# A change to a kernel

A Trainium2 kernel in raw Bass. Each change is traced through the code before it is run; then its result is given, and at the end why.

## The inputs

From the reference program:

~~~python
D_MODEL = 1024
BATCH = 1
SEQ = 256
DEPTH = 2
DEC_BATCH = 1
DEC_SEQ = 32
PAST_LEN = 512
CHUNK = 64
HEAD_DIM = 64
A_HEADS = 4
IDX_HEADS = 8
IDX_DIM = 32
TOPK_MAX = 256
B_GROUPS = 4
B_CHUNK = 128
C_HEADS = 4
D_HEADS = 4
BRANCH_WIDTH = 4 * HEAD_DIM
N_BRANCH = 4
D_FF = 2816
CONV_W = 3
Q_BLOCK = 128
ROPE_THETA = 10000.0
EPS = 1e-6
F_BIAS_INIT = 2.0
IN_SIZES = (A_HEADS * HEAD_DIM, A_HEADS * HEAD_DIM, A_HEADS * HEAD_DIM,
            IDX_HEADS * IDX_DIM, IDX_DIM, IDX_HEADS,
            B_GROUPS * HEAD_DIM, B_GROUPS * HEAD_DIM,
            C_HEADS * HEAD_DIM, C_HEADS * HEAD_DIM, C_HEADS * HEAD_DIM, C_HEADS,
            D_HEADS * HEAD_DIM, D_HEADS * HEAD_DIM, D_HEADS * HEAD_DIM)
IN_COLS = sum(IN_SIZES)
kernel_name = 'hybrid_streaming_encoder_step'
~~~

The reference program's inputs, by name, type and shape:

~~~text
x_prompt: float32 [1, 256, 1024]
x_sample: float32 [1, 32, 1024]
cache_a_k: float32 [2, 1, 512, 4, 64]
cache_a_v: float32 [2, 1, 512, 4, 64]
cache_a_kidx: float32 [2, 1, 512, 32]
cache_c_k: float32 [2, 1, 512, 4, 64]
cache_c_v: float32 [2, 1, 512, 4, 64]
cache_c_logf: float32 [2, 1, 512, 4]
cache_d_k: float32 [2, 1, 512, 4, 64]
cache_d_v: float32 [2, 1, 512, 4, 64]
state_ffn_conv: float32 [2, 1, 2, 5632]
c_prompt: float32 [1, 1024]
c_sample: float32 [1, 1024]
norm1_g: float32 [2, 1024]
norm2_g: float32 [2, 1024]
w_mod: float32 [2, 1024, 6144]
b_mod: float32 [2, 6144]
w_in: float32 [2, 1024, 3116]
f_bias: float32 [2, 4]
lnv_g: float32 [2, 256]
lnv_b: float32 [2, 256]
w_spatial: float32 [2, 4, 128, 128]
b_spatial: float32 [2, 4, 128]
w_branch: float32 [2, 4, 256, 1024]
w_gate: float32 [2, 1024, 4096]
b_gate: float32 [2, 4096]
w_out: float32 [2, 1024, 1024]
w_up: float32 [2, 1024, 5632]
w_conv: float32 [2, 3, 5632]
b_conv: float32 [2, 5632]
w_down: float32 [2, 2816, 1024]
final_g: float32 [1024]
~~~

## The kernel

This version passes the check below. Parts that the changes do not touch are left out, as marked.

~~~python
from contextlib import ExitStack
import concourse.bass as bass
from concourse import mybir
F32 = mybir.dt.float32
F32R = mybir.dt.float32r
ALU = mybir.AluOpType
ACT = mybir.ActivationFunctionType
X = mybir.AxisListType.X
P = 128
DM = 1024
DEPTH = 2
TP, TS = 256, 32
T = TP + TS
PAST = 512
HD = 64
NH = 4
# ... lines 17 to 19 left out
KT = DM // P
FT = FF // P
# ... lines 22 to 36 left out
PIECE = 1024
# ... lines 38 to 42 left out
Q_IN, Q_GATE, Q_BRANCH, Q_OUT, Q_UP = 0, 26, 58, 66, 74
Q_DOWN = Q_UP + 2 * FT
# ... lines 45 to 47 left out
UP_CHUNKS = ((0, 2), (2, 5), (5, 8))
# ... lines 49 to 78 left out
def piece_at(slot):
    return slot if slot < NIN else CHUNK0[gate_no(slot - NIN)] // KT
# ... lines 81 to 96 left out
NSPLIT = Q_DOWN + KT * 3
NPIECE = NMOD + NSPLIT
RING = 4
AHEAD = 3
# ... lines 101 to 123 left out
CC = T + 2
GAP = 2 + TP
UPB, SILB, PRODB = 0, 4, 6
def encoder(nc, x_fm, mod_first, mod_vecs, c_fm, stream, vecs, consts, final_g, keys_t, vals, kidx_t, logf_past, w_sp_t,
            y_fm, o_proj, o_ki, o_vb, o_logf, o_conv):
    with ExitStack() as ctx:
        top = [0]
        def place(name, shape, dt, at=None):
# ... lines 132 to 135 left out
            off = top[0] if at is None else at
            if at is None:
# ... lines 138 to 143 left out
        whi, _, _ = place("whi", [P, RING, PIECE], F32R)
        wlo, _, _ = place("wlo", [P, RING, PIECE], F32R)
# ... lines 146 to 149 left out
        hh, _, _ = place("hh", [P, KT, CC], F32R)
        hl, _, _ = place("hl", [P, KT, CC], F32R)
        oh, _, _ = place("oh", [P, KT, CC], F32R)
        ol, _, _ = place("ol", [P, KT, CC], F32R)
# ... lines 154 to 163 left out
        fah, _, n = place("fah", [P, FT, CC], F32R, at=proj_at)
        fal, _, n2 = place("fal", [P, FT, CC], F32R, at=proj_at + n)
        hup, _, n3 = place("hup", [P, KT, CC], F32, at=proj_at + n + n2)
# ... lines 167 to 190 left out
        conv, _, _ = place("conv", [P, 4, CC], F32, at=kv_at)
# ... lines 192 to 209 left out
        ps = ctx.enter_context(nc.psum_tensor("ps", [P, 8, 512], F32))
# ... lines 211 to 234 left out
        hi_ready = signal("hi_ready", NSPLIT)
        lo_ready = signal("lo_ready", NSPLIT)
        piece_done = signal("piece_done", NSPLIT + 24)
# ... lines 238 to 244 left out
        x_scaled = signal("x_scaled", 2 * KT)
        h_scaled = signal("h_scaled", 2 * KT)
        hh_ready = signal("hh_ready", 2 * KT)
        hl_ready = signal("hl_ready", 2 * KT)
# ... lines 249 to 312 left out
        convolved = signal("convolved", 2 * FT)
# ... lines 314 to 320 left out
        start_at = {"lo_ready": 1, "piece_done": 1, "tail_stored": 1}
        start_at["squared"] = KT
        start_at["squares_added"] = KT
        start_at.update(mod_read=MOD_A_PAIRS, rows_taken=1, rows_turned=1, mod_ready=1)
        settled = sem("settled")
        def upto(l, signal, k=None):
            n = per_layer[signal.name]
            return l * n + ((n if k is None else k) + start_at.get(signal.name, 0))
        def taken(l, tiles):
            return l * TILES2 + (tiles + 1)
        def slot_for(l, piece):
            return (l * NSPLIT + piece) % RING
# ... lines 333 to 344 left out
        def split_at(n):
            return [q for q in range(AHEAD, Q_OUT + AHEAD) if max(done(q - RING), 0) == n]
        def branch_bank(n):
            return TURN0[n] % 2 if late(TILES[n]) < 0 else BR_BANKS[late(TILES[n]) % len(BR_BANKS)]
        def up_bank(j):
            return SILB + j if j < 2 else UPB + j
# ... lines 351 to 355 left out
        def _(sp):
# ... lines 357 to 366 left out
            for l in range(DEPTH):
                def load(pair, slot):
                    for j in range(2):
                        sp.dma_start(raw[:, slot + j, :], rounds[l, pair, j]).then_inc(raw_loaded[slot + j], 16)
                def load_piece(q):
                    slot = slot_for(l, q)
                    if l or q >= RING:
                        sp.wait_ge(lo_ready, upto(l, lo_ready, q - RING + 1))
                    for tile, a, e, c in parts_of(q):
                        o = raw[:, slot, c * P:(c + e - a) * P]
                        if tile[0] == "branch":
                            w = stream[l, NMOD + NIN + 4 * KT + 2 * BRANCHES[tile[1]] + tile[2] // 4]
                            n = tile[2] % 4 * P
                            sp.dma_start(o.rearrange("p (k n) -> p k n", n=P),
                                         w.rearrange("p (k n) -> p k n", k=2)[:, a:e, n:n + P]).then_inc(raw_loaded[slot], 16)
                        else:
                            w = stream[l, stream_of(q) if tile[0] == "piece" else NMOD + NIN + KT * BRANCHES[tile[1]] + tile[2]]
                            sp.dma_start(o, w[:, a * P:e * P]).then_inc(raw_loaded[slot], 16)
# ... lines 385 to 395 left out
                def split_rounds(a, b, at):
                    with sp.Fori(0, (b - a) // 2) as r:
                        for i in range(2):
                            sp.wait_ge(lo_ready, upto(l, lo_ready, r * 4 + 2 * (a + i) - 2))
                            load(r * 2 + at // 2 + a + i, slot_for(l, 2 * (a + i)))
# ... lines 401 to 448 left out
        def _(pool):
            for s in (*bank_free, lo_ready, piece_done, tail_stored):
                pool.sem_inc(s, 1)
            for l in range(DEPTH):
                def low(slot, q):
                    pool.wait_ge(hi_ready, upto(l, hi_ready, q + 1))
                    nc.gpsimd.tensor_tensor(wlo[:, slot, :], raw[:, slot, :], whi[:, slot, :].bitcast(F32),
                                                  ALU.subtract).then_inc(lo_ready, 1)
                def lows(a, b):
                    n = (b - a) // RING
                    if n:
                        with pool.Fori(0, n) as r:
                            for j in range(RING):
                                low(slot_for(l, a + j), r * RING + (a + j))
                    for q in range(a + n * RING, b):
                        low(slot_for(l, q), q)
                def norm_low(n, a=0, b=KT):
                    high, dst, src, w = (hh, hl, work, T) if n == 1 else (oh, ol, hup, CC)
                    for k in range(a, b):
                        pool.wait_ge(hh_ready, upto(l, hh_ready, (n - 1) * KT + k + 1))
                        nc.gpsimd.tensor_tensor(dst[:, k, 0:w], src[:, k, :], high[:, k, 0:w].bitcast(F32),
                                                ALU.subtract).then_inc(hl_ready, 1)
                def lows_and_norm(q, n, steps):
                    for pieces, a, b in steps:
                        lows(q, q + pieces)
                        q += pieces
                        norm_low(n, a, b)
                        pool.sem_inc(settled, 1)
                    return q
                if l == 0:
                    pool.wait_ge(hl_ready, upto(l, hl_ready, KT))
                    q = Q_IN + 2
# ... lines 481 to 487 stand in the diff
            mm = nc.tensor.matmul
            ident = cst[:, C_ID:C_ID + P]
            def turn(out, in_):
                k = in_.shape[0]
                return mm(out, in_, ident[0:k, 0:k], start=True, stop=True, is_transpose=True)
            def mod_quad(bank, j, half, pieces):
                for g in range(4):
                    at = 32 * (4 * half + g)
                    i = mm(ps[32 * g:32 * g + 32, bank, :], cpad[:, at + 30 - 2 * j:at + 62 - 2 * j],
                           pieces[g // 2][:, (g % 2) * 512:(g % 2 + 1) * 512], start=(j + half == 0), stop=True,
                           skip_group_check=True)
                i.then_inc(mod_read, 1)
            def mod_turn(bank, blocks, taken_rows):
                pe.wait_ge(rows_taken, taken_rows)
                for m in range(4):
                    i = mm(ps[:, bank, m * 32:m * 32 + 2 * blocks], mod_rows[:, m * P:(m + 1) * P],
                           sel[:, 0:2 * blocks], start=True, stop=True, skip_group_check=True)
                i.then_inc(rows_turned, 1)
            def sum_squares(l, n):
                pe.wait_ge(squares_added, upto(l, squares_added, (n - 1) * KT))
                mm(ps[:, 7, 0:T], cst[:, C_ONE:C_ONE + P], work[:, 0, :], start=True, stop=True).then_inc(sums_ready, 1)
            pe.wait_ge(c_sig, 1)
            for n in range(MOD_A_PAIRS):
                if n == 5:
                    pe.wait_ge(start_loaded, 16 * 2)
# ... lines 513 to 516 left out
            for l in range(DEPTH):
# ... lines 518 to 524 left out
                def product(out, slot, wcols, terms, ready=None, before=0):
                    n = len(terms)
                    for i, (k, high, low) in enumerate(terms):
                        if ready is not None:
                            pe.wait_ge(ready, upto(l, ready, before + i + 1))
                        a, b = k * P * wcols[0] + wcols[1] * P, k * P * wcols[0] + wcols[1] * P + P
                        mm(out, whi[:, slot, a:b], high, start=(i == 0 and wcols[2]), stop=False)
                        mm(out, whi[:, slot, a:b], low, start=False, stop=False)
                        last = mm(out, wlo[:, slot, a:b], high, start=False, stop=(i == n - 1 and wcols[3]))
                    return last
                h_terms = [(k, hh[:, k, 0:T], hl[:, k, 0:T]) for k in range(KT)]
                up_terms = [(k, oh[:, k, :], ol[:, k, :]) for k in range(KT)]
                merged_terms = [(k, oh[:, c, 0:T], ol[:, c, 0:T]) for k, c in enumerate(MERGED_AT)]
                u_terms = {1: [(k, oh[:, k, :], ol[:, k, :]) for k in range(KT)],
                           2: [(k, hh[:, k, :], hl[:, k, :]) for k in range(KT)]}
                def first_tile(out, slot, n):
                    product(out, slot, (1, 0, True, False), u_terms[n][0:4], ul_ready, (n - 2) * KT)
                    sum_squares(l, n)
                    return product(out, slot, (1, 0, False, True), u_terms[n][4:KT], ul_ready, (n - 2) * KT + 4)
                def mixer_tile(n, out, terms, ready=None):
                    for i, (high, low) in enumerate(terms):
                        q, c = divmod(CHUNK0[n] + i, KT)
                        if i == 0 or c == 0:
                            pe.wait_ge(lo_ready, upto(l, lo_ready, q + 1))
                        if ready is not None:
                            pe.wait_ge(ready, upto(l, ready, i + 1))
                        slot, w = slot_for(l, q), slice(c * P, (c + 1) * P)
                        mm(out, whi[:, slot, w], high, start=(i == 0), stop=False)
                        mm(out, whi[:, slot, w], low, start=False, stop=False)
                        last = mm(out, wlo[:, slot, w], high, start=False, stop=(i == len(terms) - 1))
                    last.then_inc(piece_done, 1)
# ... lines 556 to 625 left out
                def d_scores(j):
# ... lines 627 to 629 left out
                    pair = ((2, slice(0, 64)), (3, slice(64, P)))
# ... lines 631 to 653 left out
                def d_values(j):
                    pe.wait_ge(wt_ready, upto(l, wt_ready, 2 * j + 2))
                    pair = [(64 * b, b, slice((2 * j + b) * 64, (2 * j + b + 1) * 64)) for b in range(2)]
# ... lines 657 to 720 left out
                def values(n, u):
# ... lines 722 to 726 left out
                    for j in (u - 1,) if u in (1, 2) else range(2):
                        pair = []
                        for b in range(2):
                            r, h = 64 * b, 2 * j + b
                            pair.append((b, ps[r:r + 64, 6 + j, :], slice(h * 64, (h + 1) * 64), slice(h * TS, (h + 1) * TS)))
# ... lines 732 to 773 left out
                def branch_tile(q):
# ... lines 775 to 786 left out
                    mixer_tile(q, ps[:, branch_bank(q), 0:T],
                               [(oh[:, 2 * i + k, 0:T], ol[:, 2 * i + k, 0:T]) for k in range(2)])
                for q, tile in enumerate(TILES):
# ... lines 790 to 796 left out
                    if l == 0 and t == 0:
                        pe.wait_ge(lo_ready, upto(l, lo_ready, 2))
                        for b in range(2):
                            pe.wait_ge(bank_free[b], taken(l, 0))
                        for k, high, low in h_terms:
                            pe.wait_ge(hl_ready, upto(l, hl_ready, k + 1))
                            for b in range(2):
                                i = product(ps[:, b, 0:T], b, (1, 0, k == 0, k == KT - 1), [(k, high, low)])
                                if k == KT - 1:
                                    i.then_inc(piece_done, 1)
                        continue
                    if l and t < NI:
                        pe.wait_ge(lo_ready, upto(l, lo_ready, q + 1))
                        pe.wait_ge(bank_free[t % 2], taken(l, t // 2))
                        o = ps[:, t % 2, 0:CC]
                        if t == 0:
                            i = first_tile(o, slot_for(l, q), 1)
                        else:
                            i = product(o, slot_for(l, q), (1, 0, True, True), u_terms[1])
                        i.then_inc(piece_done, 1)
                    else:
                        pe.wait_ge(bank_free[TURN0[q] % 2], taken(l, TURN0[q] // 2))
                        mixer_tile(q, ps[:, TURN0[q] % 2, 0:T], [(hh[:, k, 0:T], hl[:, k, 0:T]) for k in range(KT)],
                                   hl_ready if l and t == NI else None)
# ... lines 821 to 889 left out
                        attend(1, t - 42, AQ, AK, AV)
                    for n in range(mod_pairs(l)):
                        if mod_step(n) == t:
                            mod_pair(n)
                    if t == mod_step(MOD_B_PAIRS - 1) + 1:
                        mod_turn(MOD_BANK, MOD_B_PAIRS // 2, upto(l, rows_taken, 1))
                    if t == mod_step(MOD_PAIRS - 1) + 1 and l + 1 < DEPTH:
                        mod_turn(MOD_BANK, MOD_A_PAIRS // 2, upto(l, rows_taken, 2))
                for m in range(KT):
                    t = OUT_TILE + m
                    pe.wait_ge(lo_ready, upto(l, lo_ready, Q_OUT + m + 1))
                    pe.wait_ge(bank_free[t % 2], taken(l, t // 2))
                    product(ps[:, t % 2, 0:T], slot_for(l, Q_OUT + m), (1, 0, True, True), merged_terms,
                            merged_l if m == 0 else None).then_inc(piece_done, 1)
                def up_piece(slot, q, bank, convolved_tiles, ready=None):
                    pe.wait_ge(lo_ready, upto(l, lo_ready, q + 1))
                    if convolved_tiles is not None:
                        pe.wait_ge(convolved, upto(l, convolved, convolved_tiles))
                    product(ps[:, bank, 2:2 + CC], slot, (1, 0, True, True), up_terms, ready, KT).then_inc(piece_done, 1)
                for j in range(NU):
                    pe.wait_ge(lo_ready, upto(l, lo_ready, Q_UP + j + 1))
                    o = ps[:, up_bank(j), 2:2 + CC]
                    if j == 0:
                        pe.wait_ge(pads_ready, upto(l, pads_ready, 1))
                        i = first_tile(o, slot_for(l, Q_UP), 2)
                    else:
# ... lines 916 to 937 stand in the diff
                pe.wait_ge(convolved, upto(l, convolved, 2 * FT - 2))
                pe.sem_inc(settled, 1)
                for m in range(KT):
                    k0 = 0
                    t = DOWN_TILE + m
                    pe.wait_ge(bank_free[t % 2], taken(l, t // 2))
                    for c in range(3):
                        n = 3 * m + c
                        pe.wait_ge(lo_ready, upto(l, lo_ready, Q_DOWN + n + 1))
                        if m == 0:
                            pe.wait_ge(fal_ready, upto(l, fal_ready, k0 + DOWN_SPLIT[c]))
                        terms = [(k, fah[:, k0 + k, :], fal[:, k0 + k, :]) for k in range(DOWN_SPLIT[c])]
                        product(ps[:, t % 2, 0:CC], slot_for(l, Q_DOWN + n), (1, 0, c == 0, c == 2), terms).then_inc(piece_done, 1)
                        k0 += DOWN_SPLIT[c]
            pe.wait_ge(squares_added, upto(DEPTH, squares_added, -1))
            mm(ps[:, 7, 0:T], cst[:, C_ONE:C_ONE + P], work[:, 0, :], start=True, stop=False)
            pe.wait_ge(squared, upto(DEPTH, squared, 0))
            mm(ps[:, 7, 0:T], cst[:, C_ONE:C_ONE + P], work[:, KT - 1, :], start=False, stop=True).then_inc(sums_ready, 1)
        @block.scalar
        def _(act):
            A = nc.scalar.activation
            eps = cst[:, C_EPS:C_EPS + 1]
            def exp_and_log():
                nc.scalar.preload_act_table_set("natural_log_exp_and_others")
            exp_and_log()
            act.wait_ge(c_loaded, 16)
# ... lines 964 to 969 left out
            for l in range(DEPTH):
# ... lines 971 to 974 left out
                def high(q):
                    slot = slot_for(l, q)
                    act.wait_ge(raw_loaded[slot], loaded(l, q))
                    if l or q >= RING:
                        act.wait_ge(piece_done, upto(l, piece_done, done(q - RING)))
                    else:
                        act.wait_ge(piece_done, upto(l, piece_done, 0))
                    A(whi[:, slot, :], raw[:, slot, :], ACT.Copy).then_inc(hi_ready, 1)
                def high_in_loop(r, q, k, step):
                    slot = slot_for(l, q)
                    act.wait_ge(raw_loaded[slot], loaded(l, q, r * (16 * step // RING)))
                    act.wait_ge(piece_done, upto(l, piece_done, r * step + k))
                    A(whi[:, slot, :], raw[:, slot, :], ACT.Copy).then_inc(hi_ready, 1)
                def split_pieces(a, b):
                    for q in range(a, b):
                        if q + AHEAD < NSPLIT + (AHEAD if l + 1 < DEPTH else 0):
                            high(q + AHEAD)
                def u_shift(n):
                    u = oh if n == 1 else hh
# ... lines 994 to 997 left out
                def u_high(n, m):
                    u = oh if n == 1 else hh
# ... lines 1000 to 1006 left out
                def norm_high(n, a, b):
                    h, src, w = (hh, work, T) if n == 1 else (oh, hup, CC)
                    for k in range(a, b):
                        act.wait_ge(h_scaled, upto(l, h_scaled, (n - 1) * KT + k + 1))
                        A(h[:, k, 0:w], src[:, k, :], ACT.Copy).then_inc(hh_ready, 1)
# ... lines 1012 to 1017 left out
                if l == 0:
                    root(1)
                    for q in range(AHEAD):
                        high(q)
                    norm_high(1, 0, KT)
                else:
                    high(AHEAD)
                    root(1)
                    high(AHEAD + 1)
                    for t in range(NI):
                        take_scaled(t)
                        if t + 2 < NI:
                            high(AHEAD + t + 2)
                        norm_high(1, *IN_CHUNKS[t])
                def take_proj(t, bank):
                    act.wait_ge(piece_done, upto(l, piece_done, t + 1))
                    A(proj[:, t, :], ps[:, bank, 0:T], ACT.Copy, scale=cst[:, C_QS + t:C_QS + t + 1]).then_inc(bank_free[bank], 1)
                def take_gate(q, b, m):
                    g, t = KT * b + m, TURN0[q]
                    act.wait_ge(piece_done, upto(l, piece_done, q + 1))
# ... lines 1038 to 1075 left out
                def take_out(j, t):
                    A(oh[:, t, 0:T], ps[:, 6 + j, 0:T], ACT.Copy).then_inc(oh_ready, 1)
# ... lines 1078 to 1127 left out
                def merged_high(m):
                    act.wait_ge(merged, upto(l, merged, m + 1))
                    A(oh[:, MERGED_AT[m], 0:T], ps[:, branch_bank(branch_no(KT * (NB - 1) + m)), 0:T], ACT.Copy).then_inc(merged_h, 1)
                for q, tile in enumerate(TILES):
                    if l == 0 or q >= NI:
                        for p in split_at(q):
                            high(p)
# ... lines 1135 to 1210 left out
                high(Q_OUT + AHEAD)
                act.wait_ge(merged_l, upto(l, merged_l))
                u_shift(2)
                for m in range(KT):
                    square(m, OUT_TILE + m)
                    u_high(2, m)
                    high(Q_OUT + m + 1 + AHEAD)
# ... lines 1218 to 1232 left out
                def up_tile(p, odd, g, r):
                    u = 2 * odd + g
                    at = (lambda base: bass.ds(p + base, 1)) if not isinstance(p, int) else \
                        (lambda base: slice(p + base, p + base + 1))
                    if g == 1 and (r is not None or p >= 2):
                        act.wait_ge(product_ready, upto(l, product_ready, p - 1))
                    if r is None:
                        act.wait_ge(up_shifted, upto(l, up_shifted, 2 * p + g + 1))
                    act.wait_ge(state_in, upto(l, state_in, p * 2 + (g + 1)))
                    bank = up_bank(u) if r is None and p == 0 else UPB + u
                    A(conv[:, u, :], ps[:, bank, 2:2 + CC], ACT.Identity, scale=vec[:, at(V_CONV + 2 * 2 * FT + g * FT)],
                      bias=vec[:, at(V_CB + g * FT)])
                    ends = ps[:, bank:bank + 1, TP:TP + 68].rearrange("p o (s c) -> p o s c", s=2)[:, :, :, 0:2]
                    A(tail[:, at(g * FT)], ends, ACT.Copy).then_inc(tap_ready, 1)
                    if r is not None:
                        q = Q_UP + 2 * odd + 4 + g + RING
                        high_in_loop(r, q, done(q - RING), RING)
                def silu(p, odd):
                    act.wait_ge(convolved, upto(l, convolved, p * 2 + 1))
                    if not isinstance(p, int) or p >= 2:
                        act.wait_ge(product_ready, upto(l, product_ready, p - 1))
                    A(ps[:, SILB + odd, 0:CC], conv[:, 2 * odd, :], ACT.Silu).then_inc(silued, 1)
                def product_high(p, odd):
                    act.wait_ge(product_ready, upto(l, product_ready, p + 1))
                    A(fah[:, bass.ds(p, 1), :] if not isinstance(p, int) else fah[:, p:p + 1, :],
                            ps[:, PRODB + odd:PRODB + odd + 1, 0:CC], ACT.Copy).then_inc(fah_ready, 1)
# ... lines 1259 to 1261 left out
                for j in range(3):
                    shift_up(j)
                    high(Q_UP + RING + j)
                    norm_high(2, *UP_CHUNKS[j])
# ... lines 1266 to 1269 left out
                high(Q_UP + RING + 3)
# ... lines 1271 to 1299 left out
        def _(dve):
# ... lines 1301 to 1308 left out
            V.tensor_tensor(cpad[:].rearrange("p (k n) -> p k n", n=32)[:, 0:KT, 30:32], cs, cmod[:, :, 0:2], ALU.mult).then_inc(c_sig, 1)
            def newton(link, n):
                y, v = rstd[:], ps[:, 7, 0:T]
                link(V.scalar_tensor_tensor(v, v, n * EPS, y, ALU.add, ALU.mult))
                link(V.scalar_tensor_tensor(v, v, -0.5 / n, y, ALU.mult, ALU.mult))
                link(V.scalar_tensor_tensor(y, v, 1.5, y, ALU.add, ALU.mult))
            def add_square(l, n, k):
# ... lines 1316 to 1321 left out
                last = KT - 1 if l < DEPTH else KT - 2
                V.tensor_tensor(work[:, 0, :] if k == last else ps[:, 7, 0:T], ps[:, 7, 0:T], work[:, k, :],
                                ALU.add).then_inc(squares_added, 1)
            def mod_take(bank, pairs_read):
                dve.wait_ge(mod_read, pairs_read)
                V.tensor_copy(mod_rows[:], ps[:, bank, :]).then_inc(rows_taken, 1)
            def mod_add(bank, turned_rows, m0, blocks, at):
                dve.wait_ge(rows_turned, turned_rows)
                for m in range(4):
                    tiles = slice(m0 + m, m0 + 4 * blocks, 4)
                    i = V.tensor_tensor(mod[:, tiles, :],
                                        ps[:, bank, m * 32:m * 32 + 2 * blocks].rearrange("p (j g) -> p j g", g=2),
                                        mvec[:, at + m:at + 4 * blocks:4].unsqueeze(2).broadcast_to([P, blocks, 2]), ALU.add)
                i.then_inc(mod_ready, 1)
            def norm_scale(link, n, scale_at, g_at):
                link(V.tensor_scalar(norm_a[:, n], mod[:, scale_at:scale_at + KT, :], 1.0, None, ALU.add))
                link(V.tensor_tensor(norm_a[:, n], norm_a[:, n], mvec[:, g_at].unsqueeze(2).broadcast_to([P, KT, 2]), ALU.mult))
# ... lines 1339 to 1355 left out
            for k in range(KT):
                V.tensor_tensor(work[:, k, :], x[:, k, :], rstd[:], ALU.mult).then_inc(x_scaled, 1)
            mod_take(0, MOD_A_PAIRS)
            for q in range(2):
                dve.wait_ge(hi_ready, upto(0, hi_ready, q + 1))
                V.tensor_tensor(wlo[:, q, :], raw[:, q, :], whi[:, q, :].bitcast(F32), ALU.subtract).then_inc(lo_ready, 1)
            mod_add(0, 1, 0, MOD_A // 4, 0)
            dve.wait_ge(mod_ready, 1)
            norm_scale(first_link, 0, KT, slice(M_G1, M_G1 + KT))
            count = [0]
            for l in range(DEPTH):
                def in_order(ins, at=0):
                    count[0] += 1
                    ins.then_inc(dve_own, 1)
                    dve.wait_ge(dve_own, count[0] + at)
                def affine(n, k, scaled):
                    for g, (a, b) in enumerate(((0, TP), (TP, T))):
                        o = work[:, k, a:b] if n == 1 else hup[:, k, a + 2 * g:b + 2 * g]
                        i = V.tensor_scalar(o, scaled[:, a:b], norm_a[:, n - 1, k, g:g + 1],
                                            mod[:, 24 * (n - 1) + k, g:g + 1], ALU.mult, ALU.add)
                    i.then_inc(h_scaled, 1)
                def normed(n, a, b):
                    half = [ps[:, bank, 2:2 + T] for bank in (6, 2 if n == 1 else 1)]
                    at = (n - 1) * KT
                    for k in range(a, b + 1):
                        if k < b:
                            if k > 1:
                                dve.wait_ge(h_scaled, upto(l, h_scaled, at + k - 1))
                            V.tensor_tensor(half[k % 2], x[:, k, :], ps[:, 7, 0:T], ALU.mult).then_inc(x_scaled, 1)
# ... lines 1385 to 1390 stand in the diff
                    gap = ps[:, bank, at + TP:at + TP + 2]
                    if scale is None:
                        in_order(V.tensor_copy(shifts[:, j, :], gap))
                        st = V_ST + 2 * (j % 2) * FT + j // 2 * 2
                        V.tensor_copy(gap, vec[:, st:st + 2]).then_inc(state_in, 1)
                    else:
                        V.tensor_scalar(shifts[:, j, :], gap, scale, None, ALU.mult)
                    for a, b, c in ((0, TP, at), (TP, T, at + TP + 2)):
                        o = ps[:, bank, c:c + b - a]
                        i = V.tensor_tensor(o, o, rstd[:, a:b], ALU.mult)
                    i.then_inc(in_scaled if t < Q_OUT else up_scaled, 1)
                def add_back(m, tile, gate_at, cols):
                    for g, ((a, b), c) in enumerate(zip(((0, TP), (TP, T)), cols)):
                        i = V.scalar_tensor_tensor(x[:, m, a:b], ps[:, tile % 2, c:c + b - a], mod[:, gate_at + m, g:g + 1],
                                                   x[:, m, a:b], ALU.mult, ALU.add)
                    i.then_inc(bank_free[tile % 2], 1)
                def u_low(n, m, tile):
                    dve.wait_ge(bank_free[tile % 2], taken(l, tile // 2 + 1))
                    if m:
                        dve.wait_ge(ul_ready, upto(l, ul_ready, (2 - n) * KT + m))
                    in_order(V.tensor_copy(ps[:, 6, 0:T], x[:, m, :]))
                    if n == 2:
                        add_square(l, 2, m)
                    else:
                        add_square(l + 1, 1, m)
                    dve.wait_ge(uh_ready, upto(l, uh_ready, (2 - n) * KT + m + 1))
                    uh, ul = (oh, ol) if n == 1 else (hh, hl)
# ... lines 1418 to 1420 left out
                    for g, (a, b, o) in enumerate(((0, TP, 0), (TP, T, TP + 2))):
                        i = V.scalar_tensor_tensor(ul[:, m, o:o + b - a], ps[:, 6, a:b], norm_a[:, n - 1, m, g:g + 1],
                                                   uh[:, m, o:o + b - a].bitcast(F32), ALU.mult, ALU.subtract)
                    i.then_inc(ul_ready, 1)
                def first_low(k):
                    dve.wait_ge(hh_ready, upto(l, hh_ready, k + 1))
                    V.tensor_tensor(hl[:, k, 0:T], work[:, k, :], hh[:, k, 0:T].bitcast(F32), ALU.subtract).then_inc(hl_ready, 1)
                if l == 0:
                    for k in range(KT):
                        dve.wait_ge(x_scaled, upto(l, x_scaled, k + 1))
                        affine(1, k, work[:, k, :])
# ... lines 1432 to 1435 left out
                else:
                    dve.wait_ge(rstd_guess, upto(l, rstd_guess, 1))
                    newton(in_order, DM)
                    for t in range(NI):
# ... lines 1440 to 1442 left out
                        normed(1, *IN_CHUNKS[t])
                def rotate(n):
# ... lines 1445 to 1447 left out
                    V.tensor_tensor(ps[:, b, 0:T], ps[:, b, 0:T], cst[:, sin:sin + T], ALU.mult)
                    in_order(V.tensor_tensor(scr[:, n % 2, :], proj[:, t, :], cst[:, cos:cos + T], ALU.mult))
                    V.tensor_tensor(proj[:, t, :], ps[:, b, 0:T], scr[:, n % 2, :], ALU.add).then_inc(roped, 1)
                parts = ((0, P, P), (P, 2 * P, P), (3 * P, PAST + TS, TS))
                def add_score(n):
# ... lines 1453 to 1458 left out
                    if h == 0:
                        V.tensor_scalar(s, d, w, None, ALU.mult).then_inc(scored, 1)
                    else:
                        dve.wait_ge(scored, upto(l, scored, n))
                        V.scalar_tensor_tensor(s, d, w, s, ALU.mult, ALU.add).then_inc(scored, 1)
                def choose(c, rounds, last=False):
# ... lines 1465 to 1472 left out
                    if last:
                        V.tensor_scalar(s, s, 0.5 * (TAKEN + INADMISSIBLE), MASKED, ALU.is_gt, ALU.mult).then_inc(chosen, 1)
                def take_low(j, t, k):
                    dve.wait_ge(oh_ready, upto(l, oh_ready, k + 1))
                    V.tensor_tensor(ol[:, t, 0:T], ps[:, 6 + j, 0:T], oh[:, t, 0:T].bitcast(F32), ALU.subtract).then_inc(ol_ready, 1)
# ... lines 1478 to 1512 left out
                def normalise(n, c):
# ... lines 1514 to 1517 left out
                    if c < 2:
                        nk = (c + 1) * P
                        in_order(V.reciprocal(small[:, 12:12 + NH], small[:, 8:8 + NH]))
                        i = V.tensor_tensor(probs[:, 0:NH * nk].rearrange("p (b j k) -> p b j k", b=2, j=2), lg4(c),
                                            quad(small[:, 12:12 + NH]).unsqueeze(3).broadcast_to([P, 2, 2, nk]), ALU.mult)
                    else:
                        nk = PAST + TS
                        in_order(V.reciprocal(small[:, 12:13], small[:, 8:9]))
                        i = V.tensor_scalar(probs[:, 0:nk], flat[:, 1024:1024 + nk], small[:, 12:13], None, ALU.mult)
# ... lines 1527 to 1541 left out
                def merged_low(m):
# ... lines 1543 to 1545 left out
                    V.tensor_tensor(ol[:, c, 0:T], y, oh[:, c, 0:T].bitcast(F32), ALU.subtract).then_inc(merged_l, 1)
                def weigh(b, m):
# ... lines 1548 to 1550 left out
                    dve.wait_ge(piece_done, upto(l, piece_done, n + 1))
# ... lines 1552 to 1556 left out
                    if b == 0:
                        V.tensor_tensor(sums_m[:, m, :], y, gb[:, g % GB, :], ALU.mult).then_inc(bank_free[TURN0[n] % 2], 1)
                    else:
                        V.tensor_tensor(y, y, gb[:, g % GB, :], ALU.mult).then_inc(weighted, 1)
# ... lines 1561 to 1586 left out
                for tile in TILES:
# ... lines 1588 to 1606 left out
                    if t == 7:
                        rotate(2)
                        V.tensor_tensor(wsp[:], wsp[:], cst[:, C_SPAT:C_SPAT + P].unsqueeze(1).broadcast_to([P, 4, P]), ALU.mult).then_inc(spatial_masked, 1)
# ... lines 1610 to 1612 left out
                    if t == 11:
                        dve.wait_ge(mean_ready, upto(l, mean_ready))
                        for j in range(2):
                            i = V.scalar_tensor_tensor(proj[:, BV + j, :], ps[:, 7, 0:T], -1.0 / 256, proj[:, BV + j, :], ALU.mult, ALU.add)
                        i.then_inc(centred, 1)
                    if t == 9:
                        dve.wait_ge(w_spread, upto(l, w_spread))
                        w4 = small[:, 48:56].rearrange("p (j h) -> p j h", j=2)
                        in_order(V.tensor_tensor(w4, ps[:, 7, 32:32 + IH].rearrange("p (j h) -> p j h", j=2),
                                                 quarters[:].unsqueeze(1).broadcast_to([P, 2, 4]), ALU.mult))
                        in_order(V.tensor_reduce(small[:, 56:58], w4, X, ALU.add))
                        for j in range(2):
                            i = V.tensor_scalar(w_rows[:, j, :], sel[:], small[:, 56 + j:57 + j], None, ALU.mult)
# ... lines 1626 to 1635 left out
                    if t == 14:
                        dve.wait_ge(b_guess, upto(l, b_guess))
                        newton(in_order, 256)
                        in_order(V.tensor_tensor(proj[:, BV:BV + 2, :], proj[:, BV:BV + 2, :],
                                                 rstd[:].unsqueeze(1).broadcast_to([P, 2, T]), ALU.mult))
                        for j in range(2):
                            i = V.tensor_scalar(proj[:, BV + j, :], proj[:, BV + j, :], vec[:, V_LG + j:V_LG + j + 1],
                                                vec[:, V_LB + j:V_LB + j + 1], ALU.mult, ALU.add)
                        i.then_inc(vb_ready, 1)
                    if t == 15:
# ... lines 1646 to 1649 left out
                        in_order(V.tensor_tensor_scan(fcum[:, 0:TP], ones8(TP), lf[:, 0:TP], 0.0, ALU.mult, ALU.add))
                        in_order(V.tensor_tensor_scan(fcum[:, TP:TP + PAST], ones8(PAST), lfp[:], 0.0, ALU.mult, ALU.add))
                        in_order(V.tensor_tensor_scan(fcum[:, TP + PAST:], ones8(TS), lf[:, TP:T],
                                                      fcum[:, TP + PAST - 1:TP + PAST], ALU.mult, ALU.add))
                    if t == 16:
                        for b in range(2):
                            r = 64 * b
                            V.tensor_scalar(fr8[r:r + 8], fcum[:], cst[0:8, C_FR:C_FR + 1], cst[0:8, C_FR + 1:C_FR + 2], ALU.mult, ALU.add)
                            for j in range(2):
                                h = 2 * j + b
                                x0, x1 = (cst[0:8, C_FL + 2 * h + i:C_FL + 2 * h + i + 1] for i in range(2))
                                V.tensor_scalar(fl8[r:r + 8, j, 0:TP], fcum[:, 0:TP], x0, x1, ALU.mult, ALU.add)
                                i = V.tensor_scalar(fl8[r:r + 8, j, TP:T], fcum[:, TP + PAST:], x0, x1, ALU.mult, ALU.add)
# ... lines 1663 to 1665 left out
                    if t == 19:
                        dve.wait_ge(spatial_ready, upto(l, spatial_ready))
                        for j in range(2):
# ... lines 1669 to 1672 left out
                            V.tensor_tensor(ps[:, 6 + j, 0:T], ps[:, 6 + j, 0:T], proj[:, BU + j, :], ALU.mult).then_inc(b_gated, 1)
# ... lines 1674 to 1714 left out
                    if t == 54:
                        dve.wait_ge(mod_ready, upto(l, mod_ready, 1))
                        norm_scale(in_order, 1, 4 * KT, slice(l * NMV + M_G2, l * NMV + M_G2 + KT))
                    if t == mod_step(MOD_B_PAIRS - 1) + 1:
                        mod_take(MOD_BANK, upto(l, mod_read, MOD_B_PAIRS))
                    if t == mod_step(MOD_B_PAIRS - 1) + 2:
                        mod_add(MOD_BANK, upto(l, rows_turned, 1), MOD_A, MOD_B_PAIRS // 2, l * NMV + MOD_A)
                    if t in last_rounds:
                        choose(2, last_rounds[t], t == 47)
                    if l + 1 < DEPTH:
                        if t == mod_step(MOD_PAIRS - 1) + 1:
                            mod_take(MOD_BANK, upto(l, mod_read, MOD_PAIRS))
                        if t == mod_step(MOD_PAIRS - 1) + 2:
                            mod_add(MOD_BANK, upto(l, rows_turned, 2), 0, MOD_A_PAIRS // 2, (l + 1) * NMV)
                dve.wait_ge(merged_l, upto(l, merged_l))
                V.memset(hup[:, :, TP:TP + 2], 0.0)
                V.memset(ps[:, 2:6, 0:2], 0.0).then_inc(pads_ready, 1)
                for m in range(KT):
                    dve.wait_ge(piece_done, upto(l, piece_done, done(Q_OUT + m)))
                    add_back(m, OUT_TILE + m, 16, (0, TP))
                    u_low(2, m, OUT_TILE + m)
                for b in range(2):
                    dve.wait_ge(bank_free[b], taken(l, DOWN_TILE // 2))
                V.memset(ps[:, 0:2, 0:2], 0.0).then_inc(pads_ready, 1)
                dve.wait_ge(rstd_guess, upto(l, rstd_guess, 2))
                newton(in_order, DM)
                for j in range(3):
# ... lines 1742 to 1748 stand in the diff
                        (lambda base: slice(p + base, p + base + 1))
                    st = V_ST + 2 * g * FT
                    state = bass.ds(p * 2 + st, 2) if not isinstance(p, int) else slice(p * 2 + st, p * 2 + st + 2)
                    w = [vec[:, at(V_CONV + j * 2 * FT + g * FT)] for j in range(2)]
                    up = ps[:, up_bank(u) if isinstance(p, int) and p == 0 else UPB + u, :]
                    if not isinstance(p, int) or 2 * p + g >= NU:
                        dve.wait_ge(piece_done, upto(l, piece_done, p * 2 + (done(Q_UP) + g)))
                        V.tensor_copy(up[:, GAP:GAP + 2], vec[:, state]).then_inc(state_in, 1)
                    dve.wait_ge(tap_ready, upto(l, tap_ready, p * 2 + (g + 1)))
                    conv_link(V.scalar_tensor_tensor(conv[:, u, :], up[:, 1:1 + CC], w[1], conv[:, u, :], ALU.mult, ALU.add))
                    V.scalar_tensor_tensor(conv[:, u, :], up[:, 0:CC], w[0], conv[:, u, :], ALU.mult, ALU.add).then_inc(convolved, 1)
                def multiply(p, odd):
                    dve.wait_ge(silued, upto(l, silued, p + 1))
                    dve.wait_ge(convolved, upto(l, convolved, p * 2 + 2))
                    V.tensor_tensor(ps[:, PRODB + odd, 0:CC], ps[:, SILB + odd, 0:CC], conv[:, 2 * odd + 1, :], ALU.mult).then_inc(product_ready, 1)
                def product_low(p, odd):
                    dve.wait_ge(fah_ready, upto(l, fah_ready, p + 1))
                    o = (bass.ds(p, 1) if not isinstance(p, int) else slice(p, p + 1))
                    V.tensor_tensor(fal[:, o, :], ps[:, PRODB + odd:PRODB + odd + 1, 0:CC], fah[:, o, :].bitcast(F32), ALU.subtract).then_inc(fal_ready, 1)
                def conv_link(ins):
                    in_order(ins, conv_at[0])
                conv_at = [0]
                def pair(p, odd, first=False):
                    convolve(p, odd, 0)
                    if not first:
                        multiply(p - 1, 1 - odd)
# ... lines 1775 to 1777 left out
                scale_tile(Q_UP + 3, up_bank(3), 2, None)
# ... lines 1779 to 1791 left out
                if l + 1 < DEPTH:
                    dve.wait_ge(mod_ready, upto(l, mod_ready, 2))
                    norm_scale(in_order, 0, KT, slice((l + 1) * NMV + M_G1, (l + 1) * NMV + M_G1 + KT))
                for m in range(KT):
                    dve.wait_ge(piece_done, upto(l, piece_done, done(Q_DOWN + 3 * m + 2)))
# ... lines 1797 to 1808 left out
            for k in range(0, KT, 2):
                V.tensor_tensor(work[:, k:k + 2, :], x[:, k:k + 2, :], rstd[:].unsqueeze(1).broadcast_to([P, 2, T]),
                                ALU.mult).then_inc(y_ready, 1)
# ... lines 1812 to 1814 left out
def _constants(np):
# ... lines 1816 to 1818 left out
    for at, width in ((C_PA, HD), (C_PI, IDX)):
        half = width // 2
        partner = j // width * width + (j % width + half) % width
# ... lines 1822 to 1832 left out
    for width, cos_at, sin_at in ((HD, C_COSA, C_SINA), (IDX, C_COSI, C_SINI)):
        half = width // 2
        inv = np.float32(10000.0) ** (-np.arange(half, dtype=np.float32) / np.float32(half))
        ang = inv[np.arange(P) % half][:, None] * pos[None, :]
        c[:, cos_at:cos_at + T] = np.cos(ang)
        c[:, sin_at:sin_at + T] = np.sin(ang) * np.where(np.arange(P) % width < half, -1, 1)[:, None]
# ... lines 1839 to 1849 left out
def _layout(np, a):
# ... lines 1851 to 1869 left out
    for l in range(DEPTH):
# ... lines 1871 to 1881 left out
        s[Q_OUT:Q_UP] = tiles_of(a["w_out"][l])
        s[Q_UP:Q_DOWN].reshape(FT, 2, P, PIECE)[:, 0] = tiles_of(a["w_up"][l][:, :FF])
        s[Q_UP:Q_DOWN].reshape(FT, 2, P, PIECE)[:, 1] = tiles_of(a["w_up"][l][:, FF:])
# ... lines 1885 to 1912 left out
def kernel(**inputs):
# ... lines 1914 to 1923 left out
    rows = r["o_proj"].transpose(1, 0, 4, 3, 2).reshape(6, DEPTH, T, NH, HD)
# ... lines 1925 to 1929 left out
    ak, av, ck, cv, dk, dv = (split(rows[i]) for i in range(6))
    return (np.ascontiguousarray(y[None, :TP]), np.ascontiguousarray(y[None, TP:]), *ak, *av, *ki, vb, *ck, *cv, *lf, *dk, *dv,
            np.ascontiguousarray(conv[:, :, 0:2]), np.ascontiguousarray(conv[:, :, 2:4]))
~~~

## The check

Each version is built for the chip and then run in the instruction-level simulator with its race detector on. The run must end, and the outputs must be finite and agree with the reference within bounds. A version can fail by a data race, a semaphore race, a deadlock, NaN or inf, wrong values, a read of memory that it has not written, or a refusal by the build. The simulator fills memory that was never written with NaN and refuses most reads of bytes that still belong to an earlier tile.

## Change 1, to the kernel above

~~~diff
--- before.py
+++ after.py
@@ -481,7 +481,7 @@
                 else:
                     q = lows_and_norm(Q_IN + AHEAD, 1, ((3, 0, 1), (1, 1, 4), (1, 4, KT)))
                 lows(q, Q_UP + AHEAD)
-                q = lows_and_norm(Q_UP + AHEAD, 2, ((2, 0, KT),))
+                q = lows_and_norm(Q_UP + AHEAD, 2, ((2, 0, UP_CHUNKS[1][1]), (1, UP_CHUNKS[1][1], KT)))
                 lows(q, NSPLIT + (AHEAD if l + 1 < DEPTH else 0))
         @block.tensor
         def _(pe):
@@ -916,22 +916,38 @@
                         i = product(o, slot_for(l, Q_UP + j), (1, 0, True, True), u_terms[2])
                     i.then_inc(piece_done, 1)
                 pe.wait_ge(pads_ready, upto(l, pads_ready, 2))
-                def up_highs_first(slot, q, bank, convolved_tiles, ready=None):
-                    o = ps[:, bank, 2:2 + CC]
-                    pe.wait_ge(hi_ready, upto(l, hi_ready, q + 1))
-                    if convolved_tiles is not None:
-                        pe.wait_ge(convolved, upto(l, convolved, convolved_tiles))
-                    for k, high, low in up_terms:
+                def passes(j, chunks, weights=whi, rows=oh, ready=None, last=False):
+                    slot = slot_for(l, Q_UP + 4 + j)
+                    for k in range(*chunks):
                         if ready is not None:
                             pe.wait_ge(ready, upto(l, ready, KT + k + 1))
-                        mm(o, whi[:, slot, k * P:(k + 1) * P], high, start=(k == 0), stop=False)
-                        mm(o, whi[:, slot, k * P:(k + 1) * P], low, start=False, stop=False)
-                    pe.wait_ge(lo_ready, upto(l, lo_ready, q + 1))
-                    for k, high, low in up_terms:
-                        i = mm(o, wlo[:, slot, k * P:(k + 1) * P], high, start=False, stop=(k == KT - 1))
-                    i.then_inc(piece_done, 1)
-                for j in range(4):
-                    up_highs_first(slot_for(l, Q_UP + j), Q_UP + 4 + j, UPB + j, j + 1 if j >= 2 else None, hl_ready if j == 0 else None)
+                        i = mm(ps[:, UPB + j, 2:2 + CC], weights[:, slot, k * P:(k + 1) * P], rows[:, k, :],
+                               start=(weights is whi and rows is oh and k == 0), stop=(last and k == chunks[1] - 1))
+                    if last:
+                        i.then_inc(piece_done, 1)
+                early = UP_CHUNKS[1][1]
+                pe.wait_ge(hi_ready, upto(l, hi_ready, Q_UP + 6))
+                for j in range(2):
+                    for k in range(early):
+                        passes(j, (k, k + 1), ready=hh_ready)
+                        passes(j, (k, k + 1), rows=ol, ready=hl_ready)
+                for k in range(early, KT):
+                    for j in range(2):
+                        passes(j, (k, k + 1), ready=hh_ready)
+                pe.wait_ge(lo_ready, upto(l, lo_ready, Q_UP + 5))
+                passes(0, (0, KT), weights=wlo)
+                passes(0, (early, KT), rows=ol, ready=hl_ready, last=True)
+                passes(1, (early, KT), rows=ol)
+                pe.wait_ge(lo_ready, upto(l, lo_ready, Q_UP + 6))
+                passes(1, (0, KT), weights=wlo, last=True)
+                for j in range(2, 4):
+                    pe.wait_ge(hi_ready, upto(l, hi_ready, Q_UP + 4 + j + 1))
+                    pe.wait_ge(convolved, upto(l, convolved, j + 1))
+                    for k in range(KT):
+                        passes(j, (k, k + 1))
+                        passes(j, (k, k + 1), rows=ol)
+                    pe.wait_ge(lo_ready, upto(l, lo_ready, Q_UP + 4 + j + 1))
+                    passes(j, (0, KT), weights=wlo, last=True)
                 with pe.Fori(0, 2 * FT // 4 - 2) as r:
                     for j in range(4):
                         up_piece(slot_for(l, Q_UP + j), r * 4 + (Q_UP + 8 + j), UPB + j, r * 4 + (j + 5))
@@ -1385,6 +1401,13 @@
                         if k > a:
                             dve.wait_ge(x_scaled, upto(l, x_scaled, at + k))
                             affine(n, k - 1, half[(k - 1) % 2])
+                def normed_in_turn(a, b):
+                    half = ps[:, 6, 2:2 + T]
+                    for k in range(a, b):
+                        dve.wait_ge(h_scaled, upto(l, h_scaled, KT + k))
+                        V.tensor_tensor(half, x[:, k, :], ps[:, 7, 0:T], ALU.mult).then_inc(x_scaled, 1)
+                        dve.wait_ge(x_scaled, upto(l, x_scaled, KT + k + 1))
+                        affine(2, k, half)
                 def scale_tile(t, bank, at, scale):
                     dve.wait_ge(piece_done, upto(l, piece_done, done(t)))
                     j = t if t < Q_OUT else t - Q_UP
@@ -1742,7 +1765,10 @@
                     scale_tile(Q_UP + j, up_bank(j), 2, None)
                     if j == 0:
                         in_order(V.tensor_copy(ps[:, 7, 0:T], rstd[:]))
-                    normed(2, *UP_CHUNKS[j])
+                    if j < 2:
+                        normed(2, *UP_CHUNKS[j])
+                    else:
+                        normed_in_turn(*UP_CHUNKS[j])
                 def convolve(p, odd, g):
                     u = 2 * odd + g
                     at = (lambda base: bass.ds(p + base, 1)) if not isinstance(p, int) else \
~~~

### Trace

1. The diff, hunk by hunk.
   - Pool: the second `lows_and_norm` becomes two steps, (2 pieces, k 0..4) and (1 piece, k 5..7). It touches `wlo`, `ol`, `lo_ready`, `hl_ready`, and adds one `settled` increment per layer.
   - PE: `up_highs_first` for four tiles becomes `passes`. Tiles Q_UP+4 and Q_UP+5 share their start over PSUM banks 0 and 1; tiles 6 and 7 follow one at a time on banks 2 and 3. A PE wait on `hh_ready` is new.
   - DVE: `normed_in_turn` is defined, with its `half` in bank 6 only.
   - DVE: chunk j=2 (k 5..7) uses it; chunks 0 and 1 keep `normed`.

2. Pool counts. Q_UP = 74 and FT = 22, so Q_DOWN = 118 and NSPLIT = 142. The new order is low 77, low 78, norm 0..4, low 79, norm 5..7, then `lows(80, ...)`.
   - For l=0, b = 145, giving 65 pieces: 16 loop rounds over 80..143, then 144.
   - For l=1, b = 142, giving 62 pieces: 15 rounds over 80..139, then 140 and 141.
   - Each `low` uses `slot_for(l, a + j)`, and `RING` rounds preserve the slot. Pieces still come in order with none repeated, so `lo_ready` keeps its meaning.

3. Does the extra `settled` increment disturb a wait? `settled = sem("settled")` has no `signal` count, and the printed lines contain only increments of it, from Pool and PE. A wait in the omitted lines cannot be judged.

4. PE slots. `slot = slot_for(l, Q_UP + 4 + j)` equals the old `slot_for(l, Q_UP + j)`, since RING is 4. For l=0, NSPLIT plays no part: 78 gives slot 2 and 79 gives slot 3. For l=1 the offset is 142, giving slots 0 and 1. The wait `hi_ready >= upto(l, hi_ready, Q_UP + 6)` means pieces up to 79 have been split, covering both tiles' `whi`. `wlo` of 78 is read after `lo_ready` at Q_UP+5 and that of 79 after Q_UP+6. All four weight operands are therefore covered.

5. Are all products present, each once? Early = `UP_CHUNKS[1][1]` = 5.
   - Tile 0: `whi*oh` k 0..4 then 5..7; `whi*ol` 0..4 then `(early, KT)`; `wlo*oh` 0..7. That is 24 matmuls.
   - Tile 1 has the same 24, ending with `wlo`.
   - Tiles 2 and 3: 16 in the k loop plus 8 `wlo`.
   - `start` needs `weights is whi and rows is oh and k == 0`, which is true once per tile, at its first matmul. `stop` comes only with `last=True` at k = 7.
   Tile 0 and tile 1 are open together but in different banks. The Trainium skill's PSUM page confines a `first_mm` clear to the one 2 KiB bank holding the output, so tile 1's start leaves tile 0's sum alone.

6. Operand readiness. `oh[k]` needs `hh_ready` KT+k+1, which `norm_high(2, ...)` increments on ACT; `ol[k]` needs `hl_ready` KT+k+1 from Pool. In the first loop tile 0 waits for both per k. In the second loop `hh_ready` is waited for k = 5, 6, 7. `passes(1, (early, KT), rows=ol)` carries no wait, but it follows tile 0's `ol` waits to KT+8 on the same queue. Tiles 2 and 3 come later still. Every operand read has its producer's increment ahead of it.

7. Bank 1 is the sharp place: `normed(2, ...)` has `half` in banks 6 and 1. Can PE start tile 1 in bank 1 while DVE still uses it?
   - Chunk 0 (k 0, 1) writes bank 1 at k=1; chunk 1 (k 2..4) writes it at k=3. At k=5 of that loop `k < b` is false, so there is no write, only `affine(4)` from bank 6.
   - PE order: the outer loop is over j, so all of tile 0's five k steps precede tile 1. Tile 0's last wait is `hl_ready` KT+5.
   - `hl_ready` KT+5 comes from Pool after `hh_ready` KT+5, which comes from ACT after `h_scaled` KT+5, the increment of `affine(4)`. `affine(3)`, bank 1's last reader, is earlier on DVE, whose queue the skill gives as strict FIFO; its own increment is KT+4.
   Tile 1's first write is thus behind every DVE access of bank 1 in the early chunks.

8. The late chunk, k 5..7, would have used bank 1 under `normed`. `normed_in_turn` uses `ps[:, 6, 2:2 + T]`. For k=5 it waits `h_scaled` KT+5 (affine 4 has finished reading bank 6), writes, waits `x_scaled` KT+6, then runs affine(5). For k=7 it waits KT+7 and KT+8. It makes three increments of each semaphore, so per-layer totals stay 2*KT. Its operands, SBUF `x` and one PSUM input, are legal for VectorE.

9. Bank 0 and the pad columns. `pe.wait_ge(pads_ready, upto(l, pads_ready, 2))` still precedes every pass; DVE gave that after waiting for both `bank_free` semaphores. Neither `half` nor the matmul touches columns 0:2, so the zeros survive. Nothing printed on ACT touches bank 0 or 1 here: pair p=0 uses `up_bank` 4 and 5, p=1 uses 2 and 3.

10. Banks 2 and 3. The old code waited `convolved` at j+1 for j ≥ 2, and the new one does the same: 3 then 4. Tile Q_UP+2 in bank 2 is the third convolved and Q_UP+3 the fourth, so their readers are finished.

11. Is there a cycle? ACT runs high(78), norm 0..1, high(79), norm 2..4, high(80), norm 5..7, high(81). high(78..81) need `piece_done` of 74..77, all finished by PE before `passes`. PE's wait for `hi_ready` 79 needs norm_high 0..1, hence DVE's chunk 0, which waits on no pass. Pool's low 79 needs only high 79. Loads of 80 and 81 need `lo_ready` of piece 77, given at the start of Pool's first step. Loads of 82 and 83 need low 79, which now comes sooner. `convolved` 3 and 4 rest on the first four tiles, done earlier. No arrow runs back to a pass.

12. Reuse after the passes. ACT may overwrite slot 78 only after `piece_done` of that piece, attached to tile 0's last matmul. Matmuls complete in program order, per the skill's TensorE page, so all 24 reads have finished. Tile 1's increment follows, so the order 78, 79, 80, 81 in `piece_done` is kept.

13. Weighing. No fault is met in the printed lines. The riskiest new access is tile 1's early start in bank 1 beside DVE's normalisation; the `hl_ready` waits of tile 0's k = 0..4, placed wholly before it, close the early part, and `normed_in_turn` on bank 6 closes the late part. What remains open is the omitted text, chiefly `settled` users. The forecast is that the version should pass.

Verdict before the run: it passes the check (chance of passing: 88 in 100).

### Result

The version passed the check. It also gave the right result on a Trainium2 chip.

## Why change 1 passed

A near version failed with a data race:

~~~text
PsumBankConflict: PSUM bank conflict (core 0): PE WRITE(ps) and the earlier DVE READ(ps) both use PSUM bank 1, partitions 0-31, and nothing orders them: the earlier instruction is DVE instruction #407 and engine PE is only synchronized with DVE instructions through #399.
[cut]
~~~

From that version to this one (the hunks that bear on the fault; one other is left out):

~~~diff
--- before.py
+++ after.py
@@ -917,31 +917,36 @@
                     i.then_inc(piece_done, 1)
                 pe.wait_ge(pads_ready, upto(l, pads_ready, 2))
-                def high_passes(j, chunks, ready=None):
-                    o, slot = ps[:, UPB + j, 2:2 + CC], slot_for(l, Q_UP + 4 + j)
-                    for k, high, low in up_terms[chunks]:
+                def passes(j, chunks, weights=whi, rows=oh, ready=None, last=False):
+                    slot = slot_for(l, Q_UP + 4 + j)
+                    for k in range(*chunks):
                         if ready is not None:
                             pe.wait_ge(ready, upto(l, ready, KT + k + 1))
-                        mm(o, whi[:, slot, k * P:(k + 1) * P], high, start=(k == 0), stop=False)
-                        mm(o, whi[:, slot, k * P:(k + 1) * P], low, start=False, stop=False)
-                def low_passes(j):
-                    o, slot = ps[:, UPB + j, 2:2 + CC], slot_for(l, Q_UP + 4 + j)
-                    pe.wait_ge(lo_ready, upto(l, lo_ready, Q_UP + 4 + j + 1))
-                    for k, high, low in up_terms:
-                        i = mm(o, wlo[:, slot, k * P:(k + 1) * P], high, start=False, stop=(k == KT - 1))
-                    i.then_inc(piece_done, 1)
+                        i = mm(ps[:, UPB + j, 2:2 + CC], weights[:, slot, k * P:(k + 1) * P], rows[:, k, :],
+                               start=(weights is whi and rows is oh and k == 0), stop=(last and k == chunks[1] - 1))
+                    if last:
+                        i.then_inc(piece_done, 1)
+                early = UP_CHUNKS[1][1]
                 pe.wait_ge(hi_ready, upto(l, hi_ready, Q_UP + 6))
-                early = UP_CHUNKS[1][1]
-                high_passes(0, slice(0, early), hl_ready)
-                high_passes(1, slice(0, early))
+                for j in range(2):
+                    for k in range(early):
+                        passes(j, (k, k + 1), ready=hh_ready)
+                        passes(j, (k, k + 1), rows=ol, ready=hl_ready)
                 for k in range(early, KT):
-                    high_passes(0, slice(k, k + 1), hl_ready)
-                    high_passes(1, slice(k, k + 1))
-                low_passes(0)
-                low_passes(1)
+                    for j in range(2):
+                        passes(j, (k, k + 1), ready=hh_ready)
+                pe.wait_ge(lo_ready, upto(l, lo_ready, Q_UP + 5))
+                passes(0, (0, KT), weights=wlo)
+                passes(0, (early, KT), rows=ol, ready=hl_ready, last=True)
+                passes(1, (early, KT), rows=ol)
+                pe.wait_ge(lo_ready, upto(l, lo_ready, Q_UP + 6))
+                passes(1, (0, KT), weights=wlo, last=True)
                 for j in range(2, 4):
                     pe.wait_ge(hi_ready, upto(l, hi_ready, Q_UP + 4 + j + 1))
                     pe.wait_ge(convolved, upto(l, convolved, j + 1))
-                    high_passes(j, slice(0, KT))
-                    low_passes(j)
+                    for k in range(KT):
+                        passes(j, (k, k + 1))
+                        passes(j, (k, k + 1), rows=ol)
+                    pe.wait_ge(lo_ready, upto(l, lo_ready, Q_UP + 4 + j + 1))
+                    passes(j, (0, KT), weights=wlo, last=True)
                 with pe.Fori(0, 2 * FT // 4 - 2) as r:
                     for j in range(4):
@@ -1397,4 +1402,11 @@
                             dve.wait_ge(x_scaled, upto(l, x_scaled, at + k))
                             affine(n, k - 1, half[(k - 1) % 2])
+                def normed_in_turn(a, b):
+                    half = ps[:, 6, 2:2 + T]
+                    for k in range(a, b):
+                        dve.wait_ge(h_scaled, upto(l, h_scaled, KT + k))
+                        V.tensor_tensor(half, x[:, k, :], ps[:, 7, 0:T], ALU.mult).then_inc(x_scaled, 1)
+                        dve.wait_ge(x_scaled, upto(l, x_scaled, KT + k + 1))
+                        affine(2, k, half)
                 def scale_tile(t, bank, at, scale):
                     dve.wait_ge(piece_done, upto(l, piece_done, done(t)))
@@ -1754,5 +1766,8 @@
                     if j == 0:
                         in_order(V.tensor_copy(ps[:, 7, 0:T], rstd[:]))
-                    normed(2, *UP_CHUNKS[j])
+                    if j < 2:
+                        normed(2, *UP_CHUNKS[j])
+                    else:
+                        normed_in_turn(*UP_CHUNKS[j])
                 def convolve(p, odd, g):
                     u = 2 * odd + g
~~~

The easiest place to break is PSUM bank 1. PE opens tile 1 there (`UPB + j`, j = 1) after tile 0's k = 0..4, while DVE still has to normalise k = 5..7.

For the early part, tile 0's last `hl_ready` wait stands at KT+5. That count follows `hh_ready` KT+5, which follows the `h_scaled` increment of affine(4), so DVE's bank 1 uses at k = 1 and k = 3 lie behind it.

For the late part no wait ahead of tile 1 covers DVE: tile 1 may start before affine(5). What keeps it right is `half = ps[:, 6, 2:2 + T]` in `normed_in_turn`, which takes DVE off bank 1.

The near version opened tile 1 early too, with `high_passes(1, slice(0, early))`, but still called `normed(2, *UP_CHUNKS[j])` for the last chunk, whose halves alternate between banks 6 and 1, so k = 5 and k = 7 used bank 1. The message reports a PE write against DVE read #407 in bank 1, with PE synchronised only through #399. The read is likely in affine(5) or affine(7), and #399 likely belongs to the work up to affine(4); the message names neither.

The rule comes from the message. The Trainium skill's PSUM page agrees: two engines on one bank and quadrant at once raise a hardware error.

The trace in hindsight. Steps 7 and 8 decided it: step 7 closed the early uses of bank 1 through `hl_ready` KT+5, and step 8 saw that `normed` would have put k = 5 and 7 back on bank 1. The near version's message confirms that this was the live risk. The recount holds: 24 matmuls per tile, pieces 80..144 and 80..141 in Pool's last run, slots 2 and 3 for l = 0, 0 and 1 for l = 1. Step 3 left open who waits on `settled`, as those lines are left out; the pass settles that the extra increment breaks nothing the check or the chip run exercised. Step 11 leaned on `done`, whose definition is left out too. Its line that low 79 needs only high 79 is too narrow: Pool's queue also puts norm 0..4 before it, though no pass feeds those, so no cycle follows.

To carry over. When a matmul is moved ahead of the end of another engine's loop, list every PSUM bank the rest of that loop still uses as scratch, and check that the semaphore count the matmul waits for covers the last use of its own bank.
